# A change to a kernel

A Trainium2 kernel in raw Bass. Each change is traced through the code before it is run; then its result is given, and at the end why.

## The inputs

From the reference program:

~~~python
D_MODEL = 1024
BATCH = 1
SEQ = 512
DEPTH = 1
GRID_W = 64
CTX_LEN = 256
DA_HEADS = 4
DA_HEAD_DIM = 64
DA_V_DIM = 2 * DA_HEAD_DIM
DA_WIDTH = DA_HEADS * DA_V_DIM
HG_HEADS = 4
HG_HEAD_DIM = 128
HG_WIDTH = HG_HEADS * HG_HEAD_DIM
MIX_WIDTH = DA_WIDTH + HG_WIDTH
IN_WIDTH = 3 * DA_WIDTH + 5 * HG_WIDTH
SPLITS = (DA_WIDTH, 2 * DA_WIDTH, 3 * DA_WIDTH, 3 * DA_WIDTH + HG_WIDTH,
          3 * DA_WIDTH + 2 * HG_WIDTH, 3 * DA_WIDTH + 3 * HG_WIDTH, 3 * DA_WIDTH + 4 * HG_WIDTH)
CTX_KV_END = 3 * DA_WIDTH + 3 * HG_WIDTH
CTX_SPLITS = (DA_WIDTH, 2 * DA_WIDTH, 2 * DA_WIDTH + HG_WIDTH, 2 * DA_WIDTH + 2 * HG_WIDTH)
CHUNK = 64
Q_BLOCK = 128
N_EXPERTS = 16
CAPACITY_FACTOR = 2
EXPERT_FF = 1024
ROPE_THETA = 10000.0
NORM_EPS = 1e-6
N_MIXERS = 3
N_LAYERS_A = len(range(0, DEPTH, N_MIXERS))
N_LAYERS_B = len(range(1, DEPTH, N_MIXERS))
N_LAYERS_C = len(range(2, DEPTH, N_MIXERS))
RMS_EPS = 1e-6
D_FF = 4 * D_MODEL
CONV_W = 4
GDN_DK = 128
GDN_DV = 128
def setup_inputs(seed=0):
    out = dict(first_inputs(seed))
    for name, value in second_inputs(seed + 1).items():
        if name != "x":
            out[name + "_2"] = value
    return out
def setup_inputs(seed=0):
    import zlib
    import numpy as np
    out = dict(_drawn_inputs(seed))
    spreads = {}
    factors = {'norm_post_ffn': 3.047,
     'norm_mix_g_2': 3.326,
     'norm_mlp_g_2': 11.962,
     'gdn_o_norm_g_2': 18.12,
     'final_norm_g_2': 7.689}
    for name, (base, spread) in spreads.items():
        noise = np.random.default_rng([zlib.crc32(name.encode()), seed]).standard_normal(out[name].shape)
        drawn = base * np.exp(spread * noise) if base else spread * noise
        out[name] = jnp.asarray(drawn.astype(out[name].dtype))
    for name, factor in factors.items():
        out[name] = (out[name] * factor).astype(out[name].dtype)
    return out
~~~

## The kernel

This version passes the check below. Parts that the changes do not touch are left out, as marked.

~~~python
import math
import numpy as np
import concourse.bass as bass
import concourse.mybir as mybir
F32 = mybir.dt.float32
F32R = mybir.dt.float32r
U8 = mybir.dt.uint8
ALU = mybir.AluOpType
ACT = mybir.ActivationFunctionType
BF16 = mybir.dt.bfloat16
FLOOR = -32768.0
AX = mybir.AxisListType
P = 128
D = 1024
KD = D // P
T = 512
TC = 256
TT = T // P
CT = TC // P
TA = T + TC
AT = TA // P
COLS = 512
GRID_W = 64
HEADS = 4
HD = 64
# ... lines 26 to 32 left out
CONV_W = 4
LEVELS = [1, 2, 4, 8, 16, 32, 64]
KB = 1024
V_C, V_CCTX, V_PREMIX, V_PREFFN, V_MIX2, V_MLP2, V_BADA, V_LB = 0, 8, 16, 24, 32, 40, 48, 96
V_ROWS = 112
V_CONV = V_ROWS
V_ALL = V_ROWS + CONV_W * 24
S_IN, S_REST, S_OUT, S_EXP, S_GIN, S_GOUT, S_MLP, S_END = 0, 8, 16, 18, 114, 122, 124, 140
RING = 4
IN_ORDER = (2, 0, 1, 3, 4, 5, 6, 7)
def shape_constants():
# ... lines 44 to 52 left out
    after = (i[:, None] > i[None, :]).astype(np.float32)
    quarter = HD // 2
    inv_freq = (np.float32(1.0) / (np.float32(10000.0) ** (np.arange(0, quarter, 2, dtype=np.float32) / np.float32(quarter))))
# ... lines 56 to 69 left out
    both = (up + low)[:half, :-1, :half]
# ... lines 71 to 78 left out
def allocate(nc):
    base = (nc.sbuf_base + 31) // 32 * 32
    def place(name, shape, at, dtype=F32):
        return nc.alloc_sbuf_tensor_at(name, shape, dtype, offset=base + at)
# ... lines 83 to 88 left out
    m.after = m.table[:, 3 * P:4 * P]
# ... lines 90 to 93 left out
    at = 64 * KB + (TABLE * 4 + 31) // 32 * 32
# ... lines 95 to 98 left out
    m.vecs = place("vecs", [P, V_ALL], at)
    at += V_ALL * 4
# ... lines 101 to 117 left out
    def arena(name, shape, kb, dtype=F32):
        size = int(np.prod(shape[1:])) * (1 if dtype == U8 else 4)
        assert kb * KB + size <= 122 * KB + 0, name
        return place(name, shape, work + int(kb * KB), dtype)
    def scratch(name, shape, kb, dtype=F32):
        return place(name, shape, kb * KB, dtype)
    def small(name, shape, at, dtype=F32):
        return place(name, shape, gates + at, dtype)
    m.arena, m.scratch, m.small = arena, scratch, small
    m.bank = nc.alloc_psum_tensor("bank", [P, 8, COLS], F32)
    return m
def slab_source(I, s):
    def cut(w, n, r=0):
        return w[r * D:(r + 1) * D, n * COLS:(n + 1) * COLS].rearrange("(k p) n -> p k n", p=P)
    if s < S_REST:
        return cut(I["w_in"][0], IN_ORDER[s - S_IN])
    if s < S_OUT:
        return I["w_ada"][0, P * (s - S_REST):P * (s - S_REST + 1), 2 * D:6 * D]
    if s < S_EXP:
        return cut(I["w_out"][0], s - S_OUT)
    if s < S_GIN:
        name, e, r = EXPERT_SLABS[s - S_EXP]
        w = I[{"g": "w_gate", "u": "w_up", "d": "w_down"}[name]]
        return w[0, e, r * COLS:(r + 1) * COLS, :].rearrange("(p k) n -> p k n", p=P)
    if s < S_GOUT:
        return cut(I["gdn_w_in_2"][0], s - S_GIN)
    if s < S_MLP:
        return cut(I["gdn_w_out_2"][0], s - S_GOUT)
    r, n = divmod(s - S_MLP, 4)
    return cut(I["mlp_w1_2"][0], 2 * r + n) if n < 2 else cut(I["mlp_w2_2"][0], n - 2, r)
# ... lines 148 to 150 left out
def slot_of(s):
    if S_IN <= s < S_OUT:
# ... lines 153 to 161 left out
def stream(eng, m, I, first, last, freed=None):
    for s in range(first, last):
        if freed is not None and slab_before(s) is not None:
            eng.wait_ge(*freed(slab_before(s)))
        eng.dma_start(slab_tile(m, s), slab_source(I, s)).then_inc(m.slab_loaded[slot_of(s)], 16)
def slab_wait(eng, m, s):
    eng.wait_ge(m.slab_loaded[slot_of(s)], 16 * loads_of(s))
# ... lines 169 to 171 left out
def split_buffers(m, tag, places):
    return [[m.arena(f"{tag}_{n}{b}", [P, KD * P], kb + off, F32R) for n, off in (("hi", 0), ("lo", 4))]
# ... lines 174 to 176 left out
def product3(pe, out, a, b, start, stop):
    for i, (x, y) in enumerate(((a[0], b[0]), (a[0], b[1]), (a[1], b[0]))):
        mm = pe.matmul(out, x, y, start=(start and i == 0), stop=(stop and i == 2))
    return mm
def keep_busy(pe, m, b, n):
    for _ in range(n):
        pe.matmul(m.bank[:, b, :], m.ident, m.table[:, 0:COLS], start=True, stop=True)
def chain(eng, sem):
    count = [0]
    def link(ins):
        count[0] += 1
        ins.then_inc(sem, 1)
        eng.wait_ge(sem, count[0])
    return link
def load_features(eng, m, I, c, h, sem):
    for j in range(2):
# ... lines 193 to 198 stand in the diff
            q = 32 * (2 * (k % 2) + j)
            mm = pe.matmul(m.bank[q:q + 32, b, :], m.silu_c[:, k, :], m.ada_part[c][:, k, j, :],
                           start=(k < 2), stop=(k >= 6), skip_group_check=True)
    return mm
def fold_rows(pe, m, b, rows):
    for n in range(4):
        mm = pe.matmul(m.bank[:, b, 4 * n:4 * n + 4], rows[:, n * P:(n + 1) * P], m.fold[:, :], start=True, stop=True)
    return mm
def set_columns(dve, m, b, c, mod_set):
    n = slice(4 * c, 4 * c + 4)
    cols = m.bank[:, b, 0:16].rearrange("p (n j s) -> p j n s", n=4, j=2)
    bias = m.vecs[:, V_BADA:V_BADA + 16].rearrange("p (j n) -> p j n", j=2)[:, :, n].unsqueeze(3).to_broadcast([P, 2, 4, 2])
    dve.tensor_tensor(m.mod[:, 0:16, :].rearrange("p (j n) s -> p j n s", j=2)[:, :, n, :], cols, bias, ALU.add).then_inc(mod_set, 1)
    dve.wait_ge(mod_set, 2 * c + 1)
    g = m.vecs[:, V_PREMIX + 4 * c:V_PREMIX + 4 * c + 4].unsqueeze(2).to_broadcast([P, 4, 2])
    dve.scalar_tensor_tensor(out=m.a1[:, n, :], in0=m.mod[:, 8 + 4 * c:12 + 4 * c, :], scalar=1.0, in1=g,
                             op0=ALU.add, op1=ALU.mult).then_inc(mod_set, 1)
def modulation(nc, m, I):
    rows = m.arena("vec_rows", [V_ROWS, P], 72)
    conv_rows = m.arena("conv_rows", [CONV_W * 24, P], 72.5)
    sig = m.arena("sig_c", [P, 16], 73)
    sc = m.silu_c
    x = m.arena("x_rows", [P, AT, D], 0)
    xn = m.xn1
    junk = m.arena("square1", [P, AT, D], 98)
    ss = m.arena("ss1", [P, AT], 86)
    sd = m.arena("sd1", [P, AT], 86.125)
    rstd = m.arena("rstd1", [P, AT], 86.25)
# ... lines 227 to 229 left out
    m.ada_staged = [m.arena(f"ada_staged{c}", [P, COLS], 56 + 2 * c) for c in range(2)]
    m.in_bufs = [(m.small("in_w_hi0", [P, KD * P], 0, F32R), m.small("in_w_lo0", [P, KD * P], 4 * KB, F32R)),
                 (m.scratch("in_w_hi1", [P, KD * P], 56, F32R), m.scratch("in_w_lo1", [P, KD * P], 60, F32R))]
    bank = m.bank
    ORDER = tuple(range(CT, AT)) + tuple(range(CT))
    rows_in = m.sem("rows_in")
    table_in, table_rest_in = m.sem("table_in"), m.sem("table_rest_in")
    m.first_part = [m.sem(f"in_first_part{i}") for i in range(3)] + [m.slab_loaded[slot_of(S_IN)]]
# ... lines 238 to 240 left out
    x_in = [m.sem(f"x_in{t}") for t in range(AT)]
    consts_set = m.sem("consts_set")
    silu_zero = m.sem("silu_zero")
    rows_ready, rows_out, cols_ready = m.sem("ada_rows_ready1"), m.sem("ada_rows_out1"), m.sem("ada_cols1")
    vecs_turned = m.sem("vecs_turned")
    vecs_ready = m.sem("vecs_ready")
    sig_ready = m.sem("sig_ready")
    silu_ready = m.sem("silu_ready")
    xn_ready = m.sem("xn1_ready")
    lat_turned, ctx_turned = m.sem("x_lat_turned"), m.sem("x_ctx_turned")
    lat_out, ctx_out = m.sem("x_lat_out"), m.sem("x_ctx_out")
    squares = m.sem("squares1")
    roots = m.sem("roots1")
    dve_step = m.sem("dve_step1")
    with nc.Block() as block:
        @block.sync
        def _(sp):
            sp.dma_start(m.table[:, 0:4 * P], I["k_table"][:, 0:4 * P]).then_inc(table_in, 16)
            for t in range(CT, AT):
# ... lines 260 to 287 stand in the diff
            pool.memset(m.ones[:, :], 1.0).then_inc(consts_set, 1)
# ... lines 289 to 302 stand in the diff
                    pe.wait_ge(vecs_ready, 1)
                if i >= 2:
                    pe.wait_ge(ctx_out, i - 1)
                for k in range(2 * i, 2 * i + 2):
                    for t in range(CT):
                        at = (k % 2) * TC + t * P
                        mm = pe.transpose(bank[:, 3 * (i % 2), at:at + P], xn[:, t, k * P:(k + 1) * P], m.ident)
                mm.then_inc(ctx_turned, 1)
            pe.wait_ge(table_in, 16)
# ... lines 312 to 335 stand in the diff
                act.wait_ge(x_in[t], 16)
                act.activation(junk[:, t, :], x[:, t, :], ACT.Square, accum_out=ss[:, t:t + 1]).then_inc(squares, 1)
                if n == TT - 1:
                    act.wait_ge(squares, TT)
                    act.activation(sd[:, CT:AT], ss[:, CT:AT], ACT.Sqrt, bias=m.eps[:, :], scale=1.0 / D).then_inc(roots, 1)
            act.wait_ge(squares, AT)
            act.activation(sd[:, 0:CT], ss[:, 0:CT], ACT.Sqrt, bias=m.eps[:, :], scale=1.0 / D).then_inc(roots, 1)
            act.wait_ge(vecs_ready, 1)
            act.activation(sig[:, :], m.vecs[:, V_C:V_C + 16], ACT.Sigmoid).then_inc(sig_ready, 1)
            for i in range(KD // 2):
                if i == 2:
                    act.wait_ge(m.first_part[0], 16)
                    act.activation(shaped(m.in_bufs[0][0], True), slab_part(m, S_IN, 0, True), ACT.Copy).then_inc(m.in_w_hi_ready, 1)
# ... lines 349 to 366 stand in the diff
                dve.tensor_scalar(xn[:, t, :], x[:, t, :], rstd[:, t:t + 1], None, ALU.mult).then_inc(xn_ready, 1)
            dve.wait_ge(sig_ready, 1)
            dve.wait_ge(vecs_ready, 1)
            dve.wait_ge(silu_zero, 1)
            dve.tensor_tensor(sc[:, :, 0:2].rearrange("p k s -> p s k"),
                              m.vecs[:, V_C:V_C + 16].rearrange("p (s k) -> p s k", s=2),
                              sig[:, :].rearrange("p (s k) -> p s k", s=2), ALU.mult).then_inc(silu_ready, 1)
            for k in range(KD):
                if k == 6:
                    dve.wait_ge(m.in_w_hi_ready, 1)
                    dve.tensor_tensor(shaped(m.in_bufs[0][1], True), slab_part(m, S_IN, 0, True), shaped(m.in_bufs[0][0], True),
                                      ALU.subtract).then_inc(m.in_w_lo_ready, 1)
# ... lines 379 to 385 stand in the diff
    bank = m.bank
    h = (m.arena("hT_hi", [P, KD, TA], 98, F32R), m.scratch("hT_lo", [P, KD, TA], 32, F32R))
    bufs = m.in_bufs
    NB = len(bufs)
    units = []
    quarters = []
    kinds = []
    for s, (name, major, ctx) in enumerate((("v", 0, 1), ("qT", 1, 0), ("kT", 1, 1), ("zf", 1, 1), ("zb", 1, 1),
                                            ("hv", 0, 1), ("hqT", 1, 0), ("hg", 0, 0))):
        dst = m.proj[name]
        off = 0 if ctx else TC
        made = [len(units) + t for t in range(AT if ctx else TT)]
        if not major:
            units += [(off + t * P, COLS, dst[:, t, :]) for t in range(len(made))]
        for i in range(4):
            if major:
                made = [len(units) + n for n in range(2 if ctx else 1)]
                units.append((TC, T, dst[:, i, TC - off:TC - off + T]))
                if ctx:
                    units.append((0, TC, dst[:, i, 0:TC]))
            quarters.append((S_IN + s, i, not major, made))
# ... lines 407 to 409 left out
    ROT = 6
    plain_end = quarters[12][3][0]
    bank_of = [u % ROT if u < plain_end else (u - plain_end) % 8 for u in range(len(units))]
    def before(u):
        return max((v for v in range(u) if bank_of[v] == bank_of[u]), default=None)
    lat, ctx = slice(TC, TA), slice(0, TC)
    h_mod, h_hi, h_lo = m.sem("h_modulated"), m.sem("h_hi_ready"), m.sem("h_lo_ready")
    c_mod, c_hi, c_lo = m.sem("hc_modulated"), m.sem("hc_hi_ready"), m.sem("hc_lo_ready")
    w_hi, w_lo = m.in_w_hi_ready, m.in_w_lo_ready
    rows_ready, rows_out, cols_ready = m.sem("ada_rows_ready2"), m.sem("ada_rows_out2"), m.sem("ada_cols2")
    part_done = m.sem("in_part_done")
    product = m.sem("in_product")
# ... lines 422 to 440 left out
    def completes(q):
        return not quarters[q][2] or quarters[q][1] == 3
    def used(q):
        if completes(q):
            return product, quarters[q][3][-1] + 1
        return part_done, sum(not completes(j) for j in range(q + 1))
# ... lines 447 to 449 left out
        return kinds[u] == "plain" and u % 2 == 1
    def emptied(u):
        if by_act(u):
            return act_out, sum(by_act(v) for v in range(u + 1))
        return dve_out, sum(by_dve(v) for v in range(u + 1))
    def turn_of(u):
        return units[u][2]
# ... lines 457 to 462 stand in the diff
            sp.dma_start(wide_masks[:, :], I["k_masks"]).then_inc(masks_in, 16)
            stream(sp, m, I, S_IN + 2, S_IN + 8, lambda s: (w_lo, 4 * (s - S_IN + 1)))
        @block.tensor
        def _(pe):
            def rotate(u):
                r = turns.index(u)
                pe.wait_ge(*emptied(u))
# ... lines 470 to 475 stand in the diff
                for u in made:
                    t0, n, _ = units[u]
                    if before(u) is not None and not (by_rows and i):
                        pe.wait_ge(*emptied(before(u)))
                    if bank_of[u] >= ROT and not (by_rows and i):
                        pe.wait_ge(by_sin, len(turns))
                    if q < 4:
                        continue
                    if by_rows:
                        for k in range(2):
                            tok = slice(t0, t0 + P)
                            mm = product3(pe, bank[:, bank_of[u], :], (h[0][:, 2 * i + k, tok], h[1][:, 2 * i + k, tok]),
                                          (hi[:, k, :], lo[:, k, :]), i == 0 and k == 0, i == 3 and k == 1)
                    else:
                        for k in range(KD):
                            mm = product3(pe, bank[:, bank_of[u], 0:n], (hi[:, k, :], lo[:, k, :]),
                                          (h[0][:, k, t0:t0 + n], h[1][:, k, t0:t0 + n]), k == 0, k == KD - 1)
                    if completes(q):
                        mm.then_inc(product, 1)
# ... lines 495 to 514 stand in the diff
                    for half in range(2):
                        pe.wait_ge(m.ada_in[1][half], 32)
                        rows_mm = feature_rows(pe, m, 6, 1, half)
                    rows_mm.then_inc(rows_ready, 1)
        @block.gpsimd
        def _(pool):
            pool.wait_ge(masks_in, 16)
# ... lines 522 to 527 left out
        def _(act):
            def leading(q):
                s, i, by_rows, _ = quarters[q]
                if s > S_IN:
                    slab_wait(act, m, s)
                elif i < 3:
                    act.wait_ge(m.first_part[i], 16)
# ... lines 535 to 554 left out
            for q in range(NQ):
# ... lines 556 to 563 left out
                for u in quarters[q][3] if completes(q) else []:
                    t0, n, dst = units[u]
                    if kinds[u] == "gate":
                        g = u - gates[0]
                        act.wait_ge(product, u + 1)
                        if g >= 2:
                            act.wait_ge(dve_gate, g - 1)
                        act.activation(sig[:, g % 2, :], bank[:, bank_of[u], :], ACT.Sigmoid).then_inc(sig_out, 1)
                    elif by_act(u):
                        act.wait_ge(product, u + 1)
                        act.activation(dst, bank[:, bank_of[u], 0:n], ACT.Sigmoid if kinds[u] == "forget" else ACT.Copy).then_inc(act_out, 1)
        @block.vector
        def _(dve):
            def rest(q):
                s, i, by_rows, _ = quarters[q]
                dve.wait_ge(w_hi, q + 1)
                hi, lo = [shaped(b, by_rows) for b in bufs[q % NB]]
                dve.tensor_tensor(lo, slab_part(m, s, i, by_rows), hi, ALU.subtract).then_inc(w_lo, 1)
            def add_turned(u):
# ... lines 583 to 585 left out
                dve.tensor_tensor(tmp[:, r % 2, :], bank[:, ROT + r % 2, :], m.sin, ALU.mult).then_inc(by_sin, 1)
# ... lines 587 to 589 left out
            def sum_lambdas():
# ... lines 591 to 595 left out
                dve.tensor_tensor(diff[:, :], m.vecs[:, V_LB:V_LB + 8], m.vecs[:, V_LB + 8:V_LB + 16], ALU.subtract).then_inc(diff_ready, 1)
# ... lines 597 to 607 left out
            for k0 in (0, KD // 2):
                if k0:
                    rest(2)
                    dve.wait_ge(rows_ready, 1)
                    dve.tensor_copy(m.ada_staged[1][:, :], bank[:, 6, :]).then_inc(rows_out, 1)
# ... lines 613 to 616 left out
                for k in range(k0, k0 + KD // 2):
# ... lines 618 to 620 left out
                    dve.tensor_tensor(h[1][:, k, ctx], m.hT[:, k, ctx], h[0][:, k, ctx], ALU.subtract).then_inc(c_lo, 1)
                    dve.wait_ge(h_hi, k + 1)
                    dve.tensor_tensor(h[1][:, k, lat], m.hT[:, k, lat], h[0][:, k, lat], ALU.subtract).then_inc(h_lo, 1)
# ... lines 624 to 626 left out
            for q in range(NQ):
# ... lines 628 to 631 left out
                for u in quarters[q][3] if completes(q) else []:
# ... lines 633 to 636 left out
                for u in quarters[q][3] if completes(q) else []:
                    t0, n, dst = units[u]
                    if kinds[u] == "gate":
                        g = u - gates[0]
                        dve.wait_ge(sig_out, g + 1)
                        dve.tensor_tensor(dst, bank[:, bank_of[u], :], sig[:, g % 2, :], ALU.mult).then_inc(dve_gate, 1)
# ... lines 643 to 646 left out
                    elif by_dve(u):
                        dve.wait_ge(product, u + 1)
                        dve.tensor_copy(dst, bank[:, bank_of[u], 0:n]).then_inc(dve_out, 1)
def attention(nc, m, I):
    bank, q, k, v, out = m.bank, m.proj["qT"], m.proj["kT"], m.proj["v"], m.mix_da
    SCALE = HD ** -0.5
    units = [(h, t) for h in range(HEADS) for t in range(TT)]
# ... lines 654 to 676 left out
    with nc.Block() as block:
        @block.sync
        def _(sp):
            stream(sp, m, I, S_REST, S_REST + 2)
        @block.tensor
        def _(pe):
# ... lines 683 to 692 left out
            def score(n):
# ... lines 694 to 696 left out
                for i, c0 in ((0, 0), (1, 0), (0, TC), (1, TC), (0, 2 * TC), (1, 2 * TC)):
                    c1 = c0 + TC
                    r = slice(HD * i, HD * (i + 1))
# ... lines 700 to 705 left out
            def apply(w):
# ... lines 707 to 712 left out
                for j in range(AT):
                    mm = pe.matmul(pv, aT[:, w % 2, j * P:(j + 1) * P], v[:, j, h * P:(h + 1) * P],
                                   start=(j == 0), stop=(j == AT - 1))
# ... lines 716 to 774 left out
def recurrence(nc, m, I):
    bank, q, hv = m.bank, m.proj["hqT"], m.proj["hv"]
    z = (m.proj["zf"], m.proj["zb"])
    kl, qr, S = m.kl, m.qr, m.states
# ... lines 779 to 792 left out
    kT = [m.arena(f"hkT{d}", [P, AT, COLS], 32 + 12 * d) for d in range(2)]
    sides = ((1, 0), (0, 1))
    orders = ([0, 1, 2, 3, 4], [1, 0, 5, 4, 3])
# ... lines 796 to 799 left out
    def total(d, l):
# ... lines 801 to 803 left out
        src = (z[d][:, :, :].rearrange("p h t -> p (h t)"), spare[d], z[d][:, :, :].rearrange("p h t -> p (h t)"), spare[d])[l]
        return src[:, 0:H * TA // LEVELS[l]]
# ... lines 806 to 809 left out
    def cut(h):
        return slice(h * P, (h + 1) * P)
# ... lines 812 to 818 left out
    product = [m.sem(f"h_product{d}") for d in range(2)]
# ... lines 820 to 822 left out
    with nc.Block() as block:
        @block.sync
        def _(sp):
            sp.wait_ge(bias_set, 2)
            for g in range(8):
                at = (2 * D + g * COLS)
                q = 32 * (g % 4)
                sp.dma_start(bias[q:q + 1, g // 4, :], I["b_ada"][0:1, at:at + COLS]).then_inc(bias_in, 16)
# ... lines 831 to 833 left out
            stream(sp, m, I, S_REST + 2, S_REST + 4, lambda s: (rest_done, s - S_REST + 1))
            sp.dma_start(m.mix_norm_w[:, 0:1], I["da_subln"].rearrange("o p -> p o")).then_inc(weights_in, 16)
            sp.dma_start(m.mix_norm_w[:, 1:2], I["hg_norm"].rearrange("o p -> p o")).then_inc(weights_in, 16)
            stream(sp, m, I, S_REST + 4, S_EXP, lambda s: (rest_done, s - S_REST + 1))
# ... lines 838 to 844 left out
        def _(dve):
            def grow_total(d, l):
                src = total(d, l).rearrange("p (n two) -> p n two", two=2)
# ... lines 848 to 851 left out
                dve.tensor_tensor(total(d, l + 1), src[:, :, 0], src[:, :, 1], ALU.mult).then_inc(total_ready[d], 1)
            def grow_query(d, l, L):
                qh, kh = sides[d]
                rows = lat_halves(qr[d], L)[:, :, :, qh, :]
                far = total(d, l).rearrange("p (h n two) -> p h n two", h=H, two=2)[:, :, TC // (2 * L):, kh:kh + 1]
                dve.wait_ge(q_side[d], l + 1)
                dve.tensor_tensor(rows, rows, far.to_broadcast([P, H, far.shape[2], L]), ALU.mult).then_inc(q_side[d], 1)
            def grow_key(d, l, L):
                qh, kh = sides[d]
                rows = halves(kl[d], L)[:, :, kh, :]
# ... lines 862 to 864 left out
                dve.tensor_tensor(rows, rows, far.to_broadcast([P, far.shape[1], L]), ALU.mult).then_inc(k_side[d], 1)
# ... lines 866 to 871 left out
            for d in range(2):
                dve.tensor_tensor(qr[d][:, :, :], q[:, :, :], z[d][:, :, TC:TA], ALU.mult).then_inc(q_side[d], 1)
            for l, L in enumerate(LEVELS):
                for d in range(2):
                    grow_total(d, l)
                for d in range(2):
                    dve.wait_ge(product[d], l + 1)
# ... lines 879 to 891 left out
            for n, (d, j) in enumerate(gains):
# ... lines 893 to 900 left out
                for h in range(H):
                    at = h * AT + orders[d][j]
# ... lines 903 to 906 left out
        def _(pe):
            def levels(l, L, d):
                qh, kh = sides[d]
                out = pair(l)
                for h in range(H):
                    for c in range(TT):
                        u = h * TT + c
                        if L < B:
                            for i in range(2):
                                at = c * P + i * B
                                mm = pe.matmul(out[i * B:(i + 1) * B, u, :].rearrange("p (n two l) -> p n two l", two=2, l=L)[:, :, qh, :],
                                               kl[d][:, h, TC + at:TC + at + B],
                                               qr[d][:, h, at:at + B].rearrange("p (n two l) -> p n two l", two=2, l=L)[:, :, qh, :],
                                               start=True, stop=True)
                        else:
                            t, s = c * P + qh * B, c * P + kh * B
                            mm = pe.matmul(out[kh * B:(kh + 1) * B, u, :], kl[d][:, h, TC + s:TC + s + B],
                                           qr[d][:, h, t:t + B], start=True, stop=True)
                mm.then_inc(product[d], 1)
            def diagonal():
                for h in range(H):
                    for c in range(TT):
                        for d in range(2):
                            for i in range(2):
                                at = c * P + i * B
                                mm = pe.matmul(diag_bank[i * B:(i + 1) * B, h * TT + c, :], kl[d][:, h, TC + at:TC + at + B],
# ... lines 933 to 970 left out
        def _(act):
# ... lines 972 to 979 left out
            for d in range(2):
                qh, kh = sides[d]
                act.wait_ge(product[d], nL)
# ... lines 983 to 994 left out
def norm_steps(m, tag, x, xn, st, gate=None, gated=None, weight=None, quarters=False):
    bank = m.bank
# ... lines 997 to 1004 left out
    def part(t, i):
        cols = slice(i * COLS, (i + 1) * COLS)
# ... lines 1007 to 1010 left out
    def cols(i):
        return slice(i * COLS, (i + 1) * COLS)
# ... lines 1013 to 1023 left out
    def act_scale(act, t):
        src, dst = part(t, 1)
        act.wait_ge(n.inverse2, t + 1)
        act.activation(dst, src, ACT.Copy, scale=st[:, 7, t:t + 1]).then_inc(n.scaled_act, 1)
# ... lines 1028 to 1048 left out
    def dve_second(dve, t):
# ... lines 1050 to 1052 left out
        if weight is None:
            src, dst = part(t, 0)
            dve.tensor_scalar(dst, src, st[:, 7, t:t + 1], None, ALU.mult).then_inc(n.scaled, 1)
# ... lines 1056 to 1058 left out
    def turn(pe, t):
# ... lines 1060 to 1063 left out
        for k in range(KD):
            if weight is None:
                src = x[:, t, :].rearrange("p (r q j) -> p r j q", r=2, j=4)[:, k // 4, k % 4, :]
            else:
                src = xn[:, t, k * P:(k + 1) * P]
            mm = pe.transpose(bank[:, 2 * t + k // 4, (k % 4) * P:(k % 4 + 1) * P], src, m.ident)
# ... lines 1070 to 1075 left out
    bank = m.bank
# ... lines 1077 to 1093 left out
def ahead_product(pe, m, u, w, h, cols):
    for k in range(KD):
        mm = product3(pe, m.bank[:, u, cols], (w[0][:, k, :], w[1][:, k, :]), (h[0][:, k, cols], h[1][:, k, cols]),
                      k == 0, k == KD - 1)
    return mm
def mix_and_project(nc, m, I):
    bank, hv, hg, da = m.bank, m.proj["hv"], m.proj["hg"], m.mix_da
# ... lines 1101 to 1144 left out
    with nc.Block() as block:
        @block.sync
        def _(sp):
            sp.dma_start(m.vecs[:, V_PREFFN:V_PREFFN + KD].rearrange("p (r j) -> p r j", r=2),
                         I["norm_pre_ffn"][0, :].rearrange("(r p j) -> p r j", r=2, j=4)).then_inc(quarter_in, 16)
# ... lines 1150 to 1155 left out
            stream(sp, m, I, S_EXP + 5, S_EXP + 6)
# ... lines 1157 to 1162 left out
            stream(sp, m, I, S_EXP, S_EXP + 2)
            spill(2)
            sp.wait_ge(n.ready, 2 * TT)
            stream(sp, m, I, S_EXP + 2, S_EXP + 5)
# ... lines 1167 to 1171 left out
        def _(pe):
            def turn_mix(t):
                pe.wait_ge(gated_out, t + 1)
                for k in range(KD):
                    src = da[:, t, k * P:(k + 1) * P] if k < HEADS else hg[:, t, (k - HEADS) * P:(k - HEADS + 1) * P]
                    mm = pe.transpose(turned_half(t, k // 4)[:, k % 4, :], src, m.ident)
# ... lines 1178 to 1183 left out
            def product_hi(t, half):
                out = bank[:, 2 * t + half, :]
                cols = slice(t * P, (t + 1) * P)
# ... lines 1187 to 1193 left out
            def product_lo(t, half):
                out = bank[:, 2 * t + half, :]
                cols = slice(t * P, (t + 1) * P)
# ... lines 1197 to 1219 left out
            for c in range(TT):
                lat = slice(c * P, (c + 1) * P)
                for h in range(HEADS):
                    cut = slice(h * P, (h + 1) * P)
                    pe.matmul(bank[:, c, cut], m.scores[:, h, lat], hv[:, CT + c, cut], start=True, stop=False)
# ... lines 1225 to 1326 left out
        def _(dve):
# ... lines 1328 to 1366 left out
            def finish(c):
# ... lines 1368 to 1370 left out
                for h in range(HEADS):
                    cut = slice(h * P, (h + 1) * P)
# ... lines 1373 to 1394 left out
            for t in range(TT):
                if t and t + 1 < TT:
                    mix_rest(t + 1)
                if t == 1:
# ... lines 1399 to 1404 left out
                    dve.scalar_tensor_tensor(out=m.a2[:, :], in0=m.mod[:, 24:32, 0], scalar=1.0,
                                             in1=m.vecs[:, V_PREFFN:V_PREFFN + KD], op0=ALU.add, op1=ALU.mult).then_inc(a2_ready, 1)
# ... lines 1407 to 1421 left out
def route(nc, m, I):
    bank = m.bank
# ... lines 1424 to 1441 left out
    with nc.Block() as block:
        @block.sync
        def _(sp):
            sp.wait_ge(m.x_kept, 16 * TT)
            stream(sp, m, I, S_EXP + 6, S_EXP + 9)
            sp.dma_start(m.table[:, 4 * P:4 * P + 2 * T], I["norm_mix_g_2"][0:1, :].partition_broadcast(P)).then_inc(m.mix_norm_in, 16)
        @block.tensor
        def _(pe):
# ... lines 1450 to 1453 left out
            keep_busy(pe, m, 5, 14)
# ... lines 1455 to 1482 left out
def output_norms(m, done):
    bank, x, xn = m.bank, m.x, m.xn3
# ... lines 1485 to 1499 left out
    early = slice(0, T // 2)
# ... lines 1501 to 1506 left out
    def rest(dve, q):
        hi, lo = [shaped(b, False) for b in m.gdn_ahead[q]]
        dve.wait_ge(w_hi, q + 1)
        dve.tensor_tensor(lo, slab_part(m, S_GIN, q, False), hi, ALU.subtract).then_inc(w_lo, 1)
# ... lines 1511 to 1520 left out
    def tensor(pe):
        for t in range(TT):
# ... lines 1523 to 1525 left out
            for half in range(2):
                cols = slice(half * COLS, (half + 1) * COLS)
# ... lines 1528 to 1586 left out
def experts(nc, m, I):
    bank = m.bank
# ... lines 1589 to 1614 left out
    at = {slab: S_EXP + n for n, slab in enumerate(EXPERT_SLABS)}
# ... lines 1616 to 1621 left out
    with nc.Block() as block:
        @block.sync
        def _(sp):
            stream(sp, m, I, S_EXP + SLOTS + 1, S_GIN + 2, used)
            sp.wait_ge(*used(X_AFTER))
            sp.dma_start(m.x[:, :, :], m.x_spill[:, :, :]).then_inc(m.x_back, 16)
            stream(sp, m, I, S_GIN + 2, S_GIN + RING, used)
# ... lines 1629 to 1752 left out
        def _(dve):
# ... lines 1754 to 1780 left out
            for e in range(EXPERTS + 1):
# ... lines 1782 to 1798 left out
                if e:
                    i, r = divmod(e - 1, 2)
                    for half in range(2):
                        dst = slice(r * H, (r + 1) * H), slice(half * COLS, (half + 1) * COLS)
# ... lines 1803 to 1805 left out
def gdn_project(nc, m, I):
    bank = m.bank
# ... lines 1808 to 1810 left out
    NB = len(bufs)
# ... lines 1812 to 1831 left out
    with nc.Block() as block:
# ... lines 1833 to 1842 left out
        def _(pe):
# ... lines 1844 to 1854 left out
            for q in range(AHEAD, QKV):
                hi, lo = [shaped(b, False) for b in bufs[q % NB]]
# ... lines 1857 to 1871 left out
            for q in range(QKV, NQ):
                n, i = divmod(q - QKV, 4)
                hi, lo = [shaped(b, True) for b in bufs[q % NB]]
# ... lines 1875 to 1886 left out
        def _(dve):
            def rest(q):
                by_rows = q >= QKV
                dve.wait_ge(w_hi, q + 1 - AHEAD)
                hi, lo = [shaped(b, by_rows) for b in bufs[q % NB]]
                dve.tensor_tensor(lo, slab_part(m, S_GIN + q // 4, q % 4, by_rows), hi, ALU.subtract).then_inc(w_lo, 1)
# ... lines 1893 to 1976 left out
    bank = m.bank
# ... lines 1978 to 1991 left out
    units = [[(K, 0), (K, 1), (K, 2), (K, 3)],
             [(K, 4), (K, 5)], [(K, 6), (K, 7)], [(Q, 0), (Q, 1), (Q, 2)], [(Q, 3), (G, 0), (Q, 4)],
             [(Q, 5), (Q, 6), (V, 0)], [(Q, 7), (V, 1), (V, 2)], [(V, 3), (V, 4)], [(V, 5), (V, 6), (V, 7)]]
# ... lines 1995 to 2194 left out
def gdn_inverse(nc, m, I):
    bank = m.bank
# ... lines 2197 to 2210 left out
    NB = 2 * TT
# ... lines 2212 to 2354 left out
def gdn_scan(nc, m, I):
    bank = m.bank
    NB = TT * 2
    S = m.arena("gdn_state", [P, 2, COLS], 112)
# ... lines 2359 to 2361 left out
    ks_ready, r_ready, new_ready, new_out, late_ready, qs_ready, o_ready, ds_ready, oi_ready, o_out, s_ready = [
        m.sem(f"scan_{n}") for n in ("ks", "r", "new", "new_out", "late", "qs", "o", "ds", "oi", "o_out", "s")]
# ... lines 2364 to 2367 left out
    with nc.Block() as block:
        @block.tensor
        def _(pe):
            for c in range(TT):
                tok = slice(c * P, (c + 1) * P)
# ... lines 2373 to 2514 left out
def gdn_project_out(nc, m, I):
    bank = m.bank
# ... lines 2517 to 2541 left out
    with nc.Block() as block:
        @block.sync
        def _(sp):
            sp.dma_start(m.x[:, :, :], m.x_spill).then_inc(x_in, 16)
            sp.dma_start(weight[:, :], I["norm_mlp_g_2"][0:1, :].partition_broadcast(P)).then_inc(weight_in, 16)
            for b, (gated, turned) in enumerate(((2, 2), (2, 2), (TT, 2), (TT, TT))):
                sp.wait_ge(gate.done, gated)
                sp.wait_ge(o_turned, 2 * turned)
                sp.dma_start(raw[b][:, :, :], slab_source(I, S_MLP)[:, :, b * P:(b + 1) * P]).then_inc(raw_in[b], 16)
# ... lines 2551 to 2646 left out
        def _(dve):
# ... lines 2648 to 2657 left out
            def ahead(q):
                hi, lo = [shaped(b, False) for b in m.mlp_bufs[q]]
                dve.wait_ge(w_hi, q + 1)
                dve.tensor_tensor(lo, raw[q][:, :, :], hi, ALU.subtract).then_inc(w_lo, 1)
# ... lines 2662 to 2712 left out
    units = [("u", 0, i) for i in range(KD)]
# ... lines 2714 to 2722 left out
def mlp(nc, m, I, out):
    bank, x = m.bank, m.x
# ... lines 2725 to 2728 left out
    NB = len(bufs)
    rows = m.arena("mlp_relu2", [P, KD, T], 64)
# ... lines 2731 to 2741 left out
    units = mlp_units(GROUPS)
    at = {unit: q for q, unit in enumerate(units)}
# ... lines 2744 to 2780 left out
    with nc.Block() as block_of_engines:
# ... lines 2782 to 2792 left out
        def _(pe):
            for u in range(AHEAD):
                ahead_product(pe, m, u, [shaped(b, False) for b in bufs[u]], h_parts, slice(T // 2, T)).then_inc(used, 1)
            def down(g, i, t):
                hi, lo = buffer_of(("d", g, i))
                _, _, pair, anew, _ = SEVEN[i // 2]
                rh, rl = row_buffer(g, i)
                tok = slice(t * P, (t + 1) * P)
# ... lines 2801 to 2809 left out
            for q, (kind, g, i) in list(enumerate(units))[AHEAD:]:
                if kind == "u":
                    pe.wait_ge(w_lo, q + 1 - AHEAD)
                    hi, lo = buffer_of((kind, g, i))
# ... lines 2814 to 2834 left out
        def _(act):
# ... lines 2836 to 2851 left out
            def square(g, i):
# ... lines 2853 to 2856 left out
                act.activation(rows[:, i, :], r[:, u % 2, :], ACT.Square).then_inc(squared, 1)
# ... lines 2858 to 2895 left out
        def _(dve):
            def rest(unit):
                hi, lo = buffer_of(unit)
                dve.wait_ge(w_hi, at[unit] + 1 - AHEAD)
                dve.tensor_tensor(lo, weight_source(unit), hi, ALU.subtract).then_inc(w_lo, 1)
            def rest_rows(g, i):
                hi, lo = row_buffer(g, i)
                dve.wait_ge(row_hi, DOWNS * g + i + 1)
                dve.tensor_tensor(lo[:, :, :], row_block(SEVEN[i // 2][1], i % 2), hi[:, :, :], ALU.subtract).then_inc(row_lo, 1)
# ... lines 2905 to 2999 left out
        mm = pe.matmul(m.bank[q:q + 32, b + g // 4, :], m.silu_c[:, k, :], w[:, g * COLS:(g + 1) * COLS],
                       start=(k == first), stop=(k == last), skip_group_check=True)
    return mm
def slab_tile(m, s):
    if S_EXP <= s < S_GIN:
        return expert_slab(m, s)
    w = m.ring[:, slot_of(s)]
    return w.rearrange("p a b -> p (a b)") if S_REST <= s < S_OUT else w
def build(nc, I, out, stop=None, dump=None):
# ... lines 3009 to 3039 left out
    NB = 2 * TT
# ... lines 3041 to 3088 left out
    I = {name: nc.dram_tensor(name, a.shape, mybir.dt.from_np(a.dtype), kind="ExternalInput").ap()
         for name, a in arrays.items()}
# ... lines 3091 to 3094 left out
~~~

## The check

Each version is built for the chip and then run in the instruction-level simulator with its race detector on. The run must end, and the outputs must be finite and agree with the reference within bounds. A version can fail by a data race, a semaphore race, a deadlock, NaN or inf, wrong values, a read of memory that it has not written, or a refusal by the build. The simulator fills memory that was never written with NaN and refuses most reads of bytes that still belong to an earlier tile.

## Change 1, to the kernel above

~~~diff
--- before.py
+++ after.py
@@ -193,6 +193,9 @@
         eng.dma_start(m.ada_part[c][:, 4 * h:4 * h + 4, j, :],
                       I["w_ada"][0, 4 * h * P:4 * (h + 1) * P, j * D + c * COLS:j * D + (c + 1) * COLS]
                       .rearrange("(k p) n -> p k n", p=P)).then_inc(sem, 16)
+def load_quarter(eng, m, I, i):
+    rows = slice(2 * i, 2 * i + 2)
+    eng.dma_start(slab_tile(m, S_IN)[:, rows, :], slab_source(I, S_IN)[:, rows, :]).then_inc(m.first_part[i], 16)
 def feature_rows(pe, m, b, c, h):
     for k in range(4 * h, 4 * h + 4):
         for j in range(2):
@@ -260,28 +263,15 @@
                 sp.dma_start(x[:, t, :], I["x"][0, (t - CT) * P:(t - CT + 1) * P, :]).then_inc(x_in[t], 16)
             for t in range(CT):
                 sp.dma_start(x[:, t, :], I["ctx"][0, t * P:(t + 1) * P, :]).then_inc(x_in[t], 16)
-            spans = [("c", V_C), ("norm_pre_mix", V_PREMIX), ("norm_pre_ffn", V_PREFFN),
-                     ("norm_mix_g_2", V_MIX2), ("norm_mlp_g_2", V_MLP2), ("b_ada", V_BADA)]
-            for name, at in spans:
-                src = I[name].rearrange("o (k p) -> (o k) p", p=P)
-                sp.dma_start(rows[at:at + src.shape[0], :], src).then_inc(rows_in, 16)
-            sp.dma_start(rows[V_CCTX:V_CCTX + KD, :], I["c_ctx"].rearrange("(k p) -> k p", p=P)).then_inc(rows_in, 16)
-            sp.dma_start(rows[V_LB:V_ROWS, :], I["hg_lower_bound"].rearrange("l d (h p) -> (l d h) p", p=P)).then_inc(rows_in, 16)
-            sp.dma_start(conv_rows[:, :], I["gdn_conv_w_2"][0].rearrange("j (k p) -> (j k) p", p=P)).then_inc(rows_in, 16)
-            def quarter(i):
-                sp.dma_start(slab_tile(m, S_IN)[:, 2 * i:2 * i + 2, :], slab_source(I, S_IN)[:, 2 * i:2 * i + 2, :]).then_inc(m.first_part[i], 16)
             load_features(sp, m, I, 0, 0, m.ada_in[0][0])
-            quarter(0)
+            load_quarter(sp, m, I, 0)
             load_features(sp, m, I, 0, 1, m.ada_in[0][1])
-            quarter(1)
+            load_quarter(sp, m, I, 1)
             sp.dma_start(m.table[:, 4 * P:TABLE], I["k_table"][:, 4 * P:TABLE]).then_inc(table_rest_in, 16)
             sp.wait_ge(lat_turned, KD)
             sp.wait_ge(ctx_turned, KD // 2)
             for h in range(2):
                 load_features(sp, m, I, 1, h, m.ada_in[1][h])
-            quarter(2)
-            quarter(3)
-            stream(sp, m, I, S_IN + 1, S_IN + 2)
         @block.gpsimd
         def _(pool):
             pool.memset(m.eps[:, :], EPS).then_inc(consts_set, 1)
@@ -289,14 +279,13 @@
             pool.memset(sc[:, :, :], 0.0).then_inc(silu_zero, 1)
         @block.tensor
         def _(pe):
-            def turn_lat(k):
-                if k >= 4:
-                    pe.wait_ge(lat_out, k - 3)
-                for t in range(CT, AT):
-                    if k == 0:
-                        pe.wait_ge(xn_ready, t - CT + 1)
+            def turn_lat(t, ks):
+                for k in ks:
+                    if k >= 4 and t == CT:
+                        pe.wait_ge(lat_out, k - 3)
                     mm = pe.transpose(bank[:, 4 + k % 4, (t - CT) * P:(t - CT + 1) * P], xn[:, t, k * P:(k + 1) * P], m.ident)
-                mm.then_inc(lat_turned, 1)
+                    if t == AT - 1:
+                        mm.then_inc(lat_turned, 1)
             def turn_ctx(i):
                 if i == 0:
                     pe.wait_ge(xn_ready, AT)
@@ -312,24 +301,35 @@
             pe.wait_ge(rows_in, 9 * 16)
             pe.transpose(bank[:, 0, 0:V_ROWS], rows[:, :], m.ident[0:V_ROWS, 0:V_ROWS])
             pe.transpose(bank[:, 0, V_CONV:V_ALL], conv_rows[:, :], m.ident[0:CONV_W * 24, 0:CONV_W * 24]).then_inc(vecs_turned, 1)
-            for k in range(4):
-                turn_lat(k)
+            keep_busy(pe, m, 2, 4)
+            for t in range(CT, AT):
+                pe.wait_ge(xn_ready, t - CT + 1)
+                turn_lat(t, range(4))
             for i in range(2):
                 turn_ctx(i)
             pe.wait_ge(silu_ready, 1)
             pe.wait_ge(m.ada_in[0][0], 32)
             feature_rows(pe, m, 1, 0, 0)
             for k in range(4, KD):
-                turn_lat(k)
+                for t in range(CT, AT):
+                    turn_lat(t, (k,))
             for i in range(2, 4):
                 turn_ctx(i)
             pe.wait_ge(m.ada_in[0][1], 32)
             feature_rows(pe, m, 1, 0, 1).then_inc(rows_ready, 1)
             pe.wait_ge(table_rest_in, 16)
-            pe.wait_ge(rows_out, 1)
+            pe.wait_ge(rows_out, 2)
             fold_rows(pe, m, 2, m.ada_staged[0]).then_inc(cols_ready, 1)
         @block.scalar
         def _(act):
+            spans = [("c", V_C), ("norm_pre_mix", V_PREMIX), ("norm_pre_ffn", V_PREFFN),
+                     ("norm_mix_g_2", V_MIX2), ("norm_mlp_g_2", V_MLP2), ("b_ada", V_BADA)]
+            for name, at in spans:
+                src = I[name].rearrange("o (k p) -> (o k) p", p=P)
+                act.dma_start(rows[at:at + src.shape[0], :], src).then_inc(rows_in, 16)
+            act.dma_start(rows[V_CCTX:V_CCTX + KD, :], I["c_ctx"].rearrange("(k p) -> k p", p=P)).then_inc(rows_in, 16)
+            act.dma_start(rows[V_LB:V_ROWS, :], I["hg_lower_bound"].rearrange("l d (h p) -> (l d h) p", p=P)).then_inc(rows_in, 16)
+            act.dma_start(conv_rows[:, :], I["gdn_conv_w_2"][0].rearrange("j (k p) -> (j k) p", p=P)).then_inc(rows_in, 16)
             act.wait_ge(consts_set, 2)
             act.activation(first_root[:, :], m.eps[:, :], ACT.Sqrt)
             for n, t in enumerate(ORDER):
@@ -349,18 +349,20 @@
                 act.wait_ge(ctx_turned, i + 1)
                 act.activation(m.hT[:, 2 * i:2 * i + 2, 0:TC], bank[:, 3 * (i % 2), :].rearrange("p (k t) -> p k t", k=2),
                                ACT.Copy).then_inc(ctx_out, 1)
+            act.wait_ge(rows_ready, 1)
+            act.activation(m.ada_staged[0][:, TC:COLS], bank[:, 1, TC:COLS], ACT.Copy).then_inc(rows_out, 1)
         @block.vector
         def _(dve):
             link = chain(dve, dve_step)
             dve.wait_ge(table_in, 16)
             halves = m.ident.rearrange("p (a j r) -> p a j r", a=2, j=2)
             dve.tensor_tensor(m.fold[:, :].rearrange("p (j s) -> p j s", j=2), halves[:, 0, :, 0:2], halves[:, 1, :, 0:2], ALU.add)
+            dve.wait_ge(vecs_turned, 1)
+            dve.tensor_copy(m.vecs[:, :], bank[:, 0, 0:V_ALL]).then_inc(vecs_ready, 1)
             dve.wait_ge(roots, 1)
             link(dve.reciprocal(rstd[:, CT:AT], sd[:, CT:AT]))
             for t in range(CT, AT):
                 dve.tensor_scalar(xn[:, t, :], x[:, t, :], rstd[:, t:t + 1], None, ALU.mult).then_inc(xn_ready, 1)
-            dve.wait_ge(vecs_turned, 1)
-            dve.tensor_copy(m.vecs[:, :], bank[:, 0, 0:V_ALL]).then_inc(vecs_ready, 1)
             dve.wait_ge(roots, 2)
             link(dve.reciprocal(rstd[:, 0:CT], sd[:, 0:CT]))
             for t in range(CT):
@@ -379,7 +381,7 @@
                 dve.wait_ge(lat_turned, k + 1)
                 dve.tensor_copy(m.hT[:, k, TC:TA], bank[:, 4 + k % 4, :]).then_inc(lat_out, 1)
             dve.wait_ge(rows_ready, 1)
-            dve.tensor_copy(m.ada_staged[0][:, :], bank[:, 1, :]).then_inc(rows_out, 1)
+            dve.tensor_copy(m.ada_staged[0][:, 0:TC], bank[:, 1, 0:TC]).then_inc(rows_out, 1)
             dve.wait_ge(cols_ready, 1)
             set_columns(dve, m, 2, 0, m.mod_set)
 def project_in(nc, m, I):
@@ -457,6 +459,9 @@
     with nc.Block() as block:
         @block.sync
         def _(sp):
+            for i in range(2, 4):
+                load_quarter(sp, m, I, i)
+            stream(sp, m, I, S_IN + 1, S_IN + 2)
             for n, name in enumerate(("q1", "k1", "q2", "k2")):
                 sp.dma_start(lv[:, n, :], I["da_lambda_" + name].partition_broadcast(P)).then_inc(lam_in, 16)
             sp.wait_ge(rows_ready, 1)
@@ -470,6 +475,7 @@
                 if r >= 2:
                     pe.wait_ge(by_sin, r - 1)
                 pe.matmul(bank[:, ROT + r % 2, :], m.rot, turn_of(u), start=True, stop=True).then_inc(turned, 1)
+            keep_busy(pe, m, ROT, 1)
             for q, (s, i, by_rows, made) in enumerate(quarters):
                 pe.wait_ge(w_lo, q + 1)
                 hi, lo = [shaped(b, by_rows) for b in bufs[q % NB]]
@@ -495,20 +501,20 @@
                     if u - 3 in turns and not (by_rows and i):
                         rotate(u - 3)
                 if q < 4:
-                    for k in range(2):
-                        if q == 1 and k == 1:
+                    steps = [(u, k) for u in made for k in range(2)] if q == 3 else [(u, k) for k in range(2) for u in made]
+                    for u, k in steps:
+                        if q == 1 and (u, k) == (0, 1):
                             pe.wait_ge(rows_out, 1)
                             fold_rows(pe, m, 7, m.ada_staged[1]).then_inc(cols_ready, 1)
-                        for u in made:
-                            if u == 0:
-                                pe.wait_ge(c_lo, 2 * i + k + 1)
-                            if u == CT:
-                                pe.wait_ge(h_lo, 2 * i + k + 1)
-                            tok = slice(units[u][0], units[u][0] + P)
-                            mm = product3(pe, bank[:, bank_of[u], :], (h[0][:, 2 * i + k, tok], h[1][:, 2 * i + k, tok]),
-                                          (hi[:, k, :], lo[:, k, :]), i == 0 and k == 0, i == 3 and k == 1)
-                            if completes(q) and k == 1:
-                                mm.then_inc(product, 1)
+                        if u == 0:
+                            pe.wait_ge(c_lo, 2 * i + k + 1)
+                        if u == CT:
+                            pe.wait_ge(h_lo, 2 * i + k + 1)
+                        tok = slice(units[u][0], units[u][0] + P)
+                        mm = product3(pe, bank[:, bank_of[u], :], (h[0][:, 2 * i + k, tok], h[1][:, 2 * i + k, tok]),
+                                      (hi[:, k, :], lo[:, k, :]), i == 0 and k == 0, i == 3 and k == 1)
+                        if completes(q) and k == 1:
+                            mm.then_inc(product, 1)
                 if not completes(q):
                     mm.then_inc(part_done, 1)
                 if q == 0:
~~~

### Trace

**Step 1. The hunks in order.**
- H1: new `load_quarter`, the old `quarter` with the engine as an argument; touches `slab_tile(m, S_IN)` rows `2i:2i+2` and `m.first_part[i]`.
- H2: SP in `modulation` loses the nine `rows_in` DMAs, `quarter(2)`, `quarter(3)` and the stream of slab `S_IN + 1`.
- H3: `turn_lat(t, ks)` is token-major; banks 4 to 7, `lat_out`, `lat_turned`, `xn_ready`.
- H4: PE gains `keep_busy(pe, m, 2, 4)` on bank 2; new loops over `turn_lat`; `rows_out` wait goes from 1 to 2; the nine `rows_in` DMAs are issued from ACT.
- H5: ACT gains `wait_ge(rows_ready, 1)` and a Copy of `bank[:, 1, TC:COLS]` to `ada_staged[0]`; DVE's copy of `m.vecs` out of bank 0 moves earlier.
- H6: DVE's copy of bank 1 shrinks to columns `0:TC`.
- H7: SP in `project_in` loads quarters 2 and 3 and slab `S_IN + 1`.
- H8: `keep_busy(pe, m, ROT, 1)` on bank 6.
- H9: the `q < 4` loop is flattened to `steps`, unit-major at `q == 3`.

**Step 2. The nine DMAs on ACT (H2, H4).** Six spans plus `c_ctx`, `hg_lower_bound` and the convolution rows make 9 increments of 16, which equals `pe.wait_ge(rows_in, 9 * 16)`. The wait is for the full total, so completion order among them does not matter. They are plain fp32 copies without cast, and ACT has a hardware descriptor queue. No wait stood in front of them on SP, so none is lost.

**Step 3. `turn_lat` counts (H3, H4).** `CT = 2`, `AT = 6`.
- First loop: t = 2 waits `xn_ready >= 1` and writes columns 0:128 of banks 4, 5, 6, 7. t = 3 waits for 2 and writes 128:256. t = 5 waits for 4, writes 384:512, and raises `lat_turned` to 1, 2, 3, 4 for k = 0..3.
- DVE reads bank `4 + k % 4` after `lat_turned >= k + 1`. At value 1, bank 4 holds all four tokens, since matmuls complete in program order. In the first loop PE then writes banks 5 to 7 only.
- Second loop: k = 4, t = 2 waits `lat_out >= 1`, DVE's copy of bank 4 for k = 0. k = 7 waits `lat_out >= 4` before bank 7. Each k increments once at t = 5, for a total of 8 = `KD`, the value SP waits for.

Counts and bank reuse hold.

**Step 4. The moved `m.vecs` copy (H5).** Does the earlier wait close a cycle? `vecs_turned` needs `table_in` and `rows_in`. ACT issues those DMAs as its first instructions with no wait, and PE's two transposes need nothing from DVE. Bank 0 is rewritten by `turn_ctx(0)`, which still carries `pe.wait_ge(vecs_ready, 1)`. No cycle, no overwrite.

**Step 5. `keep_busy(pe, m, 2, 4)` (H4).** It reads `m.ident` and `m.table[:, 0:COLS]`, that is columns 0:512 = `0:4 * P`, loaded under `table_in`, which PE has waited for. It writes bank 2. The next writer is `fold_rows` on the same engine, each matmul with `start=True`, writing columns 0:16. The reader `set_columns(dve, m, 2, ...)` takes columns 0:16 after `cols_ready`. Leftover data in columns 16:512 is not read by a printed line.

**Step 6. The split evacuation of bank 1 (H5, H6).** The lines after the change:
- PE: `feature_rows(pe, m, 1, 0, 1).then_inc(rows_ready, 1)`
- ACT: `act.wait_ge(rows_ready, 1)` then `act.activation(m.ada_staged[0][:, TC:COLS], bank[:, 1, TC:COLS], ACT.Copy).then_inc(rows_out, 1)`
- DVE: `dve.wait_ge(rows_ready, 1)` then `dve.tensor_copy(m.ada_staged[0][:, 0:TC], bank[:, 1, 0:TC]).then_inc(rows_out, 1)`
- PE: `pe.wait_ge(rows_out, 2)`

The data side is sound. Columns 0:256 and 256:512 cover the 512 columns that `fold_rows` reads. `feature_rows` writes quadrants `q = 32 * (2 * (k % 2) + j)` = 0, 32, 64, 96, so all partitions are written. The two destinations are disjoint. The wait for 2 needs both increments, so it is unambiguous.

Are the two reads ordered with each other? Both are released by the same increment of `rows_ready`.
- DVE before ACT: ACT's other waits are `consts_set`, `x_in`, `squares`, `vecs_ready`, `first_part[0]` and `ctx_turned`. `vecs_ready` is raised by DVE long before its bank 1 copy. `ctx_turned` reaches 4 on PE before `rows_ready` exists. None follows the DVE copy.
- ACT before DVE: DVE's waits on ACT are `roots`, `sig_ready` and `in_w_hi_ready`, all raised before ACT's last Copy. DVE has no wait on `rows_out`.

So ScalarE and VectorE read bank 1, all four quadrants, with nothing between them. The Trainium skill, "PSUM — Partial Sum Buffer", states that two engines on one bank and quadrant collide, a ScalarE read against a VectorE read included and on disjoint columns too, and that readers then get wrong data. Guarding must be by bank and quadrant, not by address. This is a PSUM bank conflict, and the missing order is in the program on every schedule.

**Step 7. Moved slab loads (H2, H7).** Quarters 2 and 3 signal `first_part[2]` and `first_part[3] = slab_loaded[slot_of(S_IN)]`; the increments are unchanged in number. ACT's `leading(q)` waits `first_part[i]` for i < 3. The branch for i = 3 is left out. The loads stand first on SP in `project_in`, ahead of `sp.wait_ge(rows_ready, 1)`, so they cannot be blocked by PE's progress. They were behind `lat_turned >= 8` and `ctx_turned >= 4`, and SP passes those waits in the earlier block.

**Step 8. `keep_busy(pe, m, ROT, 1)` (H8).** It writes bank 6. The last reader in `modulation` is DVE's copy at k = 6, since `4 + 6 % 4 = 6`. PE's highest `lat_out` wait is 4, which covers k = 3 only. However, DVE's bank 1 copy follows all eight copies on its queue and PE waits `rows_out >= 2` before `fold_rows`; the block boundary also lies between them, and its code is not printed. Later, `feature_rows(pe, m, 6, 1, half)` restarts each quadrant with `start=(k < 2)`, and DVE reads bank 6 after `rows_ready`. No certain fault here.

**Step 9. The flattened loop (H9).** For slab "v", `made` = units 0..5 in banks 0..5.
- q = 1: steps run (0,0)..(5,0),(0,1). The fold fires once at (0,1), where it fired before.
- q = 3, i = 3: (0,0) waits `c_lo >= 7`, (0,1) waits `c_lo >= 8` and raises `product` to 1. Unit 1 is context tokens and is covered. (2,0) and (2,1) wait `h_lo >= 7` and 8, which covers units 3 to 5.
- `product` rises in unit order to 6, so `product >= u + 1` still means unit u is complete. Its evacuation of bank u overlaps only PE writes to higher banks.

This hunk is consistent.

**Step 10. Weighing.** Steps 2 to 5, 7 and 9 close on printed lines, apart from the omitted i = 3 branch; step 8 shows no certain fault. Step 6 finds the one certain fault: ACT's read of `bank[:, 1, TC:COLS]` and DVE's read of `bank[:, 1, 0:TC]` share a bank and its quadrants with no semaphore between them. It lies at the end of `modulation`, before anything in `project_in`. The forecast is a failure by PSUM bank conflict.

Verdict before the run: it fails with a data race (chance of passing: 10 in 100).

### Result

The version failed with a data race.

~~~text
PsumBankConflict: PSUM bank conflict (core 0): Activation READ(bank) and the earlier DVE READ(bank) both use PSUM bank 1, partitions 0-31, and nothing orders them: the earlier instruction is DVE instruction #21 and engine Activation is only synchronized with DVE instructions through #15.
Prior Instruction I-342 : DVE TensorCopy wait:S[ada_rows_ready1]>=1 out=[dt.float32@ada_staged0_129_set:[[512, 128], [1, 256]]] in=[dt.float32@bank_set+512:[[4096, 128], [1, 256]]]  update:S[ada_rows_out1]++1
Current Instruction I-300 : ACT Activation wait:S[ada_rows_ready1]>=1 out=[dt.float32@ada_staged0_129_set+256:[[512, 128], [1, 256]]] in=[dt.float32@bank_set+768:[[4096, 128], [1, 256]], 0, 1, 0] func=ActivationFunctionType.Copy  update:S[ada_rows_out1]++1
~~~

## Trying a fix

Step 6 found it: Activation I-300 and DVE I-342, instruction #21, both read bank 1; Activation is synchronized only through DVE #15. The repair tried here orders the reads. Waiting for DVE's `rows_out` increment before the Activation does so and keeps the column split; a quadrant split would redistribute it.

~~~diff
--- before.py
+++ after.py
@@ -351,4 +351,5 @@
                                ACT.Copy).then_inc(ctx_out, 1)
             act.wait_ge(rows_ready, 1)
+            act.wait_ge(rows_out, 1)
             act.activation(m.ada_staged[0][:, TC:COLS], bank[:, 1, TC:COLS], ACT.Copy).then_inc(rows_out, 1)
         @block.vector
~~~

Before ACT's Copy, only DVE's copy can raise `rows_out`, so the new wait names that read alone; ACT's own increment follows the wait, and PE still counts to 2. DVE needs nothing from ACT after this wait, so no cycle arises. The remaining risk is a later fault that this one hid, in the moved loads of `project_in` or the `keep_busy` on bank 6, where some code is not printed. Chance of passing: 86 in 100.

The patched version passed the check.

The run confirms that one added wait orders the two reads; the patched version was not run on a chip. It cures the fault and gives up the overlap of the two copies. The forecast's "DVE needs nothing from ACT after this wait" is false: `cols_ready` follows ACT's Copy through `rows_out >= 2`. No cycle arises, because DVE's copy comes first. By the rule in step 6, a split by quadrants would also do, but it was not run. The moved loads were not tested alone.

## Why change 1 failed

The deciding rule is in the Trainium skill, "PSUM — Partial Sum Buffer": two engines must not access one bank and quadrant at once, two reads on disjoint columns included. Before the change DVE alone read bank 1 in `modulation`, so no such pair existed there. A chip would be harmed whenever the two reads overlap: by that page it raises `PSUM_COLLISION`, and colliding readers mostly get wrong data.

The trace in hindsight. Step 6 decided it, and the message reports the pair that it named.

In step 4, "ACT issues those DMAs" holds for `rows_in` only: the `table_in` load is the first DMA on SP, also with no wait before it, so that step's conclusion stands.

Step 9's "overlaps only PE writes to higher banks" holds within q = 3. At q = 4, unit 6 writes bank 0, and the only evacuation that the printed PE lines wait for by name before it is unit 0's, so unit 5's evacuation of bank 5 may overlap it; parts of the loops of ACT and DVE are left out. The banks differ, so this pair does not collide.

Step 7's "cannot be blocked by PE's progress" holds inside `project_in` only: in `modulation` SP must first pass its waits for `lat_turned` and `ctx_turned`, which PE raises. That step left the i = 3 branch unseen, and step 8 noted the unprinted block boundary. The patched version keeps those lines, so the check does not object to them; this settles nothing about the chip.

To carry over. When two engines access one PSUM bank and quadrant, as when an evacuation is split by columns between ScalarE and VectorE, check that something orders the two accesses, reads included: disjoint columns still collide when the accesses overlap in time, and a shared wait on the producer orders neither reader against the other.
